# A change to a kernel

A Trainium2 kernel in raw Bass. Each change is traced through the code before it is run; then its result is given, and at the end why.

## The inputs

From the reference program:

~~~python
D_MODEL = 1024
BATCH = 1
SEQ = 256
DEPTH = 1
CHUNK = 64
Q_BLOCK = 128
HEAD_DIM = 64
D_MIX = D_MODEL
SB_HEADS = 8
SB_WIDTH = SB_HEADS * HEAD_DIM
RW_WIDTH = D_MIX - SB_WIDTH
RW_HEADS = RW_WIDTH // HEAD_DIM
DECAY_LORA = 64
AAA_LORA = 64
GATE_LORA = 128
RW_PROJ = 3 * RW_WIDTH + DECAY_LORA + AAA_LORA + GATE_LORA
PROJ_WIDTH = 3 * SB_WIDTH + RW_PROJ
D_FF = 2816
FFN_HALF = 0.5
RMS_EPS = 1e-6
LNX_EPS = 64e-5
GRID_W = 64
CTX_LEN = 256
EPS = 1e-6
N_HEADS = 8
HEAD_DIM_2 = D_MODEL // 16
QK_W = N_HEADS * 2 * HEAD_DIM_2
V_W = N_HEADS * 2 * HEAD_DIM_2
ATTN_SCALE = HEAD_DIM_2 ** -0.5
ROT_FREQS = HEAD_DIM_2 // 4
ROPE_BASE = 10000.0
LAMBDA_STD = 0.1
F_GROUPS = 4
F_GROUP_DIM = D_MODEL // 8
F_W = F_GROUPS * F_GROUP_DIM
Q_OFF = 0
K_OFF = Q_OFF + QK_W
V_OFF = K_OFF + QK_W
F_OFF = V_OFF + V_W
GA_OFF = F_OFF + F_W
GF_OFF = GA_OFF + D_MODEL
PROJ_W = GF_OFF + D_MODEL
N_GROUPS = 4
EXPERTS_PER_GROUP = 4
N_EXPERTS = N_GROUPS * EXPERTS_PER_GROUP
def setup_inputs(seed=0):
    out = dict(first_inputs(seed))
    for name, value in second_inputs(seed + 1).items():
        if name != "x":
            out[name + "_2"] = value
    return out
def setup_inputs(seed=0):
    import zlib
    import numpy as np
    out = dict(_drawn_inputs(seed))
    spreads = {}
    factors = {'sb_q_norm': 3.624,
     'sb_k_norm': 3.914,
     'rw_w2': 5.597,
     'rw_a0': 3.681,
     'rw_k_k': 4.615,
     'rw_k_a': 3.308,
     'rw_ln_w': 3.91,
     'rw_ln_b': 8.0,
     'norm_ffn2': 3.319,
     'b_mod_2': 3.524,
     'norm1_g_2': 8.0,
     'norm2_g_2': 6.545,
     'lam_q1_2': 64.0,
     'lam_k1_2': 64.0,
     'lam_q2_2': 5.192,
     'lam_k2_2': 4.702,
     'subln_g_2': 8.0,
     'b_router_group_2': 8.0,
     'b_router_expert_2': 8.0,
     'final_g_2': 8.106}
    for name, (base, spread) in spreads.items():
        noise = np.random.default_rng([zlib.crc32(name.encode()), seed]).standard_normal(out[name].shape)
        drawn = base * np.exp(spread * noise) if base else spread * noise
        out[name] = __import__('jax').numpy.asarray(drawn.astype(out[name].dtype))
    for name, factor in factors.items():
        out[name] = (out[name] * factor).astype(out[name].dtype)
    return out
~~~

## The kernel

This version passes the check below. Parts that the changes do not touch are left out, as marked.

~~~python
from contextlib import ExitStack
import numpy as np
import concourse.bass as bass
from concourse import mybir
P = 128
F32 = mybir.dt.float32
F32R = mybir.dt.float32r
U32 = mybir.dt.uint32
ACT = mybir.ActivationFunctionType
ALU = mybir.AluOpType
AX_X = mybir.AxisListType.X
T = 256
# ... lines 13 to 17 left out
HD = 64
CH = 64
# ... lines 20 to 30 left out
CONSTS = {}
# ... lines 32 to 39 left out
def constant_table():
    c = np.zeros((P, N_CONST), np.float64)
    def put(name, a):
        at, n = CONSTS[name]
# ... lines 44 to 50 left out
    strict = (i[:, None] < i[None, :]) * 1.0
# ... lines 52 to 69 left out
    kn = 2 * np.pi * (np.outer(tok, tok) % T) / T
# ... lines 71 to 99 left out
    for name, (at, n) in VEC_AT.items():
# ... lines 101 to 110 left out
    for name, (at, n) in ROW_AT.items():
# ... lines 112 to 116 left out
def build(nc, a, out):
    ctx = ExitStack()
    with ctx:
# ... lines 120 to 140 left out
        for what, count, tags in (("ss", 2, ("n1", "n2", "n3", "ctx", "n4", "n5", "n6")),
                                  ("root", 2, ("n1", "n2", "n3", "ctx", "n4", "n5", "n6")),
                                  ("scaled", 2, ("n1", "n2", "n3", "ctx", "n4", "n5")),
                                  ("turned", 4, ("n1", "n2", "n3", "ctx", "n4", "n5")),
                                  ("cols_a", 4, ("ctx", "n4", "n5")),
                                  ("cols_v", 4, ("ctx", "n4", "n5")),
# ... lines 147 to 151 left out
        for group, events in shared.items():
# ... lines 153 to 156 left out
        def S(name):
            group = base.get(name, (name, 0))[0]
            if group not in sems:
                sems[group] = ctx.enter_context(nc.semaphore(group))
            return sems[group]
        def W(name, n):
            before = base.get(name, (name, 0))[1]
            return S(name), n + before if before else n
        def sb(name, shape):
            return ctx.enter_context(nc.sbuf_tensor(name, shape, F32))
# ... lines 167 to 180 left out
        ps = ctx.enter_context(nc.psum_tensor("ps", [P, 8, 512], F32))
        def C(name):
            at, n = CONSTS[name]
            return cst[:, at:at + n]
        def V(name, i=0):
            at, _ = VEC_AT[name]
            return vec[:, at + i:at + i + 1]
        def A(blk, n=1024, off=0):
            return arena[:, blk * 1024 + off:blk * 1024 + off + n]
        def AR(blk, n=1024, off=0):
            return arena_r[:, blk * 1024 + off:blk * 1024 + off + n]
        def tiles(blk, k=4, n=T, off=0):
            return A(blk, k * n, off).rearrange("p (k n) -> p k n", k=k)
        ident, ones, head_mean = C("ident"), C("ones"), C("head_mean")
        def slot(n):
            return ring[:, (n % RING) * SLOT:(n % RING + 1) * SLOT]
        def cols(n):
# ... lines 198 to 210 left out
        def hi(n):
            if N_GATES <= n < N_FO:
                if (n - N_GATES) % 2:
                    past = CONSTS["causal"][0] + P
# ... lines 215 to 280 left out
        kk, sq, kf = tiles(13), tiles(14), tiles(15)
        arz = A(16, 4096).rearrange("p (q k c j n) -> p q k c j n", q=2, k=4, c=NCH, j=2)
        b_bar, k_bar, bonus = tiles(20), tiles(21), tiles(22)
        vz = A(0, 2048).rearrange("p (q t n) -> p q t n", q=2, t=TT)
        b_tok = A(13).rearrange("p (t n) -> p t n", t=TT)
        k_tok = A(10).rearrange("p (t n) -> p t n", t=TT)
        ab_t, rb_t, ak_t, rk_t = (A(j).rearrange("p (i n) -> p i n", n=CH) for j in (6, 7, 8, 9))
# ... lines 288 to 295 stand in the diff
            return ap.rearrange("p (b two n) -> p b two n", two=2, n=2 ** level)[:, :, odd, :]
        def blocks_of_8(ap, level, odd):
            return ap.rearrange("p i (b two n) -> p i b two n", two=2, n=2 ** level)[:, :, :, odd, :]
        level_a = [A(j).rearrange("p (i n) -> p i n", n=CH) for j in (20, 21)]
        rhs_z, u_z = (A(j).rearrange("p (q n) -> p q n", q=2) for j in (20, 21))
# ... lines 301 to 330 left out
        past = CONSTS["causal"][0] + P
        row_f, zero_blk = cst[0:1, past:past + 1044], cst[:, past + 1044:past + 1172]
        w_route = cst[:, past + 1172:past + 1332].rearrange("p (k n) -> p k n", k=KT)
        logits_t = cst[:, past + 1332:past + 1588]
# ... lines 335 to 344 left out
        pick_t = cst[:, past + 1588:past + 1844].rearrange("p (t n) -> p t n", t=TT)
# ... lines 346 to 348 left out
        EPS_COL, LNX_COL = C("eps")[:, 0:1], C("eps")[:, 1:2]
        def banks(b0):
            return ps[:, b0:b0 + 2, :].rearrange("p b (f n) -> p (b f) n", f=2)
# ... lines 352 to 361 left out
        def _(sp):
# ... lines 363 to 390 left out
            for i in range(24):
                vec_, part = divmod(i, 4)
# ... lines 393 to 411 left out
            def expert_pair(e0, it, first=False):
                def load_expert(m, src):
# ... lines 414 to 421 left out
                    sp.dma_start(exp_slot(m).rearrange("p (k n) -> p k n", k=src.shape[1]), src).then_inc(
# ... lines 423 to 433 left out
            sp.dma_start(gb[:, 0, :], a["rows"][:, 0:D].broadcast_to([P, D])).then_inc(S("final_gain"), 16)
# ... lines 435 to 445 left out
        def _(pool):
# ... lines 447 to 449 left out
            c0 = VEC_AT["c_2"][0]
            for r in range(2):
                pool.tensor_copy(c_pad[:, :, r], vec[:, c0 + 8 * r:c0 + 8 * r + 8]).then_inc(S("c_padded"), 1)
            pool.wait_ge(*W("w_used", N_FFN1 + 3 * FFC))
            pool.memset(r_scan, 1.0).then_inc(S("reset_ones"), 1)
# ... lines 455 to 465 stand in the diff
                        pool.wait_ge(*W("tt_added", 2 * (level - 2) + t + 1))
                    s8 = slice(8 * t, 8 * t + 8)
                    pool.tensor_tensor(level_a[level % 2][:, s8, :], ab_t[:, s8, :],
                                       C("levels")[:, level * CH:(level + 1) * CH].unsqueeze(1).broadcast_to(
                                           [P, 8, CH]), ALU.mult).then_inc(S("level_a"), 1)
            pool.wait_ge(*W("inv_x", 12))
# ... lines 472 to 474 left out
            for j in range(4):
                gates = mod_rows.rearrange("p (v n) -> p v n", n=256)[32 * j:32 * j + 1, 2:6:3, :]
                pool.tensor_tensor(gates, gates, gate_bias[32 * j:32 * j + 1, :, :], ALU.add).then_inc(
# ... lines 478 to 485 left out
        def _(pe):
# ... lines 487 to 490 left out
            def mm(out_, lhsT, rhs, start=True, stop=True, group=False):
                return pe.matmul(out_, lhsT, rhs, start=start, stop=stop, skip_group_check=group)
# ... lines 493 to 503 left out
            def mm3(out_, w, h, start=True, stop=True, group=False):
                for i, j in ((0, 0), (1, 0), (0, 1)):
                    m = pe.matmul(out_, w[i], h[j], start=start and i + j == 0, stop=stop and j == 1,
                                  skip_group_check=group)
                return m
            def ffn(n0, tag):
                def half(n, bank, it, first=False):
                    split_weight(n, it, 6)
                    for f in range(2):
                        for k in range(KT):
                            if first and f == 0:
                                pe.wait_ge(*W(tag_of_norm[tag] + "_lo", k + 1))
                            m = mm3(ps[:, bank, f * T:(f + 1) * T],
# ... lines 517 to 564 left out
            def mod_part(i):
                vec_, part = divmod(i, 4)
                weight(N_WMOD + i)
                if i == 0:
                    pe.wait_ge(*W("c_padded", 2))
                    pe.wait_ge(*W("gram_k_masked", 8))
                if i == 16:
                    pe.wait_ge(*W("mod_kept", 1))
                w = slot(N_WMOD + i).rearrange("p (k n) -> p k n", k=2)
                at_ = 256 * (vec_ % 2)
                for k in range(2):
                    for j in range(4):
                        m = mm(ps[32 * j:32 * j + 32, 6 + vec_ // 2 % 2, at_:at_ + 256], c_pad[:, 2 * part + k, :],
                               w[:, k, 256 * j:256 * j + 256], start=part == 0 and k == 0,
                               stop=part == 3 and k == 1, group=True)
                m.then_inc(S("w_used"), 1)
# ... lines 581 to 620 left out
            def four(b0, f, sem):
                for k in range(4):
                    m = f(ps[:, b0 + k // 2, (k % 2) * T:(k % 2 + 1) * T], k)
                    if k % 2:
                        m.then_inc(S(sem), 1)
# ... lines 626 to 636 left out
            four(4, lambda o, k: mm(o, lora_g[:, k * P:(k + 1) * P], s_g), "lora_g")
# ... lines 638 to 640 left out
            four(6, lambda o, k: mm(o, head_mean, sq[:, k, :]), "kk_ms")
# ... lines 642 to 645 left out
            four(4, lambda o, k: mm(o, head_mean, bonus[:, k, :]), "bonus_sum")
# ... lines 647 to 656 left out
            four(4, lambda o, k: mm(o, head_mean, sb_sq_q[:, k, :]), "q_ms")
# ... lines 658 to 667 left out
            four(6, lambda o, k: mm(o, head_mean, sb_sq_k[:, k, :]), "k_ms")
# ... lines 669 to 682 left out
            gram(b_bar, 0, 0, "gram_b")
            gram(b_bar, 1, 2, "gram_b")
            pe.wait_ge(*W("q_ready", 1))
            pe.wait_ge(*W("kn", 1))
            pe.wait_ge(*W("k_tok", 2))
            pe.wait_ge(*W("b_tok", 2))
# ... lines 689 to 749 stand in the diff
                            m = mm(ps[half, bank, h * CH:(h + 1) * CH], w[half, i, :], r[half, i, :])
                        else:
                            m = mm(ps[half, bank, h * CH // 2:(h + 1) * CH // 2], w[half, i, :],
                                   blocks_of(r[half, i, :], level, int(what == "tt")))
                m.then_inc(S("inv_" + what), 1)
            for level in range(6):
                for t in range(TT):
                    pe.wait_ge(*W("level_a", 2 * level + t + 1))
                    if level == 0:
                        pe.wait_ge(*W("inv_init", 2))
                        pe.wait_ge(*W("sb_expo", 4))
                    else:
# ... lines 762 to 770 stand in the diff
                    if level < 5:
                        pe.wait_ge(*W("t_added", 2 * level + t))
                        inv(level, t, "t")
                    pe.wait_ge(*W("tt_added", 2 * level + t))
                    inv(level, t, "tt")
            for c in range(NCH):
                t, base = c // 2, (c % 2) * CH
                rows_ = slice(base, base + CH)
# ... lines 779 to 781 left out
                for h in range(8):
                    o = ps[rows_, 0, h * CH:(h + 1) * CH]
                    if c:
                        mm(o, arz[:, h % 2, h // 2, c, 0, :], state[:, c % 2, h // 2, :], stop=False)
                    m = mm(o, ak_t[:, 8 * t + h, :], vz[:, c % 2, t, h * HD:(h + 1) * HD], start=c == 0)
                m.then_inc(S("rec_rhs"), 1)
                mod_part(16 + 2 * c)
                pe.wait_ge(*W("rhs_kept", c + 1))
                for h in range(8):
                    m = mm(ps[rows_, 1, h * CH:(h + 1) * CH], inv_tt[:, 8 * t + h, :],
                           rhs_z[:, c % 2, h * HD:(h + 1) * HD])
                m.then_inc(S("rec_u"), 1)
                mod_part(17 + 2 * c)
# ... lines 795 to 797 left out
                if c < NCH - 1:
                    for h in range(8):
                        o = ps[(h % 2) * HD:(h % 2 + 1) * HD, 4, (h // 2) * HD:(h // 2 + 1) * HD]
                        mm(o, b_tok[:, t, h * HD:(h + 1) * HD], u_z[:, c % 2, h * HD:(h + 1) * HD], stop=False)
                        m = mm(o, k_tok[:, t, h * HD:(h + 1) * HD], vz[:, c % 2, t, h * HD:(h + 1) * HD],
# ... lines 803 to 806 left out
                for h in range(8):
                    o = ps[(h % 2) * HD:(h % 2 + 1) * HD, 2 + c % 2, (h // 2) * CH:(h // 2 + 1) * CH]
                    if c:
                        mm(o, state[:, c % 2, h // 2, :], arz[:, h % 2, h // 2, c, 1, :], stop=False)
                    mm(o, u_z[:, c % 2, h * HD:(h + 1) * HD], rb_t[:, 8 * t + h, :], start=c == 0, stop=False)
                    m = mm(o, vz[:, c % 2, t, h * HD:(h + 1) * HD], rk_t[:, 8 * t + h, :], start=False)
                m.then_inc(S("rec_y"), 1)
            pe.wait_ge(*W("y_kept", 4))
            four(0, lambda o, k: mm(o, head_mean, y_rw[:, k, :]), "y_mean")
# ... lines 816 to 818 left out
            four(2, lambda o, k: mm(o, head_mean, sq[:, k, :]), "y_var")
# ... lines 820 to 872 left out
            def scores(h):
                pe.wait_ge(*W("roped_q", 4))
                pe.wait_ge(*W("roped_k", 4))
                for t in range(TT):
                    if h:
                        pe.wait_ge(*W("att_p", 2 * (2 * (h - 1) + t + 1)))
                    for i in range(2):
                        rows_ = slice(i * HD, (i + 1) * HD)
# ... lines 881 to 1095 left out
        def _(act):
            def f(out_, in_, func, **kw):
                return act.activation(out_, in_, func, **kw)
            def fetch(func):
                f(small[:, 70:71], EPS_COL, func)
            def norm(tag):
                for t in range(TT):
# ... lines 1103 to 1108 left out
                    f(rstd[:, t:t + 1], ssum[:, t:t + 1], ACT.Sqrt, scale=1.0 / D, bias=EPS_COL).then_inc(
                        S(tag + "_root"), 1)
            def norm_cols(tag, gain, shift=None, b0=0, c=1):
                for k in range(4, 8):
                    act.wait_ge(*W(tag + "_turned", k // 2 + 1))
                    f(hall[:, c, k, :], ps[:, b0 + k // 2, (k % 2) * T:(k % 2 + 1) * T], ACT.Identity,
                      scale=gain(k), bias=shift(k) if shift else 0.0).then_inc(S(tag + "_cols_a"), 1)
            def norm_cols_hi(tag, gain):
                for k in range(KT):
                    act.wait_ge(*W(tag + "_turned", k // 2 + 1))
                    f(h_hi[:, k, :], ps[:, 4 + k // 2, (k % 2) * T:(k % 2 + 1) * T], ACT.Copy,
                      scale=gain(k)).then_inc(S(tag + "_hi"), 1)
# ... lines 1121 to 1162 left out
            def high_in(j):
                n = N_WIN + j
                act.wait_ge(*W(f"w_in_slot{n % RING}", 16 * (n // RING + 1)))
                f(win_hi(j), cols(n), ACT.Copy).then_inc(S("win_hi"), 1)
# ... lines 1167 to 1177 left out
            def copy_out(j):
                act.wait_ge(*W("w_used", N_WIN + j + 1))
                bank = ps[:, j % 4, :].rearrange("p (f n) -> p f n", f=2)
# ... lines 1181 to 1192 left out
                f(o, bank, ACT.Copy).then_inc(S("win_copied"), 1)
# ... lines 1194 to 1199 left out
            for k in range(4):
                act.wait_ge(*W("lora_w", k // 2 + 1))
                f(sig_w[:, k, :], ps[:, 4 + k // 2, (k % 2) * T:(k % 2 + 1) * T], ACT.Sigmoid,
                  bias=V("rw_w0", k)).then_inc(S("sig_w"), 1)
            for k in range(4):
                act.wait_ge(*W("lora_a", k // 2 + 1))
                f(av[:, k, :], ps[:, 6 + k // 2, (k % 2) * T:(k % 2 + 1) * T], ACT.Sigmoid,
                  bias=V("rw_a0", k)).then_inc(S("sig_a"), 1)
            copy_out(2)
            act.wait_ge(*W("cum", 1))
            f(w_in_, cum, ACT.Exp, scale=-DECAY).then_inc(S("decays"), 1)
            f(w_inv, cum, ACT.Exp, scale=DECAY).then_inc(S("decays"), 1)
            act.wait_ge(*W("cum", 2))
            f(w_ex, sig_w, ACT.Exp, scale=-DECAY).then_inc(S("decays"), 1)
# ... lines 1214 to 1219 left out
            f(sq, kk, ACT.Square).then_inc(S("kk_sq"), 1)
# ... lines 1221 to 1228 left out
            f(sq, banks(6), ACT.Sqrt, scale=float(HD)).then_inc(S("kk_norm"), 1)
# ... lines 1230 to 1244 left out
            f(sb_sq_q, banks(4), ACT.Sqrt, bias=EPS_COL).then_inc(S("q_root"), 1)
            copy_out(10)
            act.wait_ge(*W("win_copied", 11))
            f(sb_sq_k, kn, ACT.Square).then_inc(S("k_sq"), 1)
# ... lines 1249 to 1253 left out
            f(sb_sq_k, banks(6), ACT.Sqrt, bias=EPS_COL).then_inc(S("k_root"), 1)
            copy_out(12)
            act.wait_ge(*W("arz", 4))
            for t in range(TT):
                act.wait_ge(*W("k_turned", t + 1))
                f(k_tok[:, t, :], ps[:, 6 + t, :], ACT.Copy).then_inc(S("k_tok"), 1)
            bias_at = ROW_AT["b_mod_2"][0]
            gate_rows = a["rows"][:, bias_at:bias_at + 6 * D].rearrange("o (g v n) -> o g v n", g=2, v=3)
# ... lines 1262 to 1305 stand in the diff
                    act.wait_ge(*W("inv_x", i + 1))
                    if level > 1:
                        act.wait_ge(*W("inv_tt", i - 3))
                        act.wait_ge(*W("inv_t", i - 3))
                    f(inv_x[:, 8 * t:8 * t + 8, :], ps[:, t, :].rearrange("p (i n) -> p i n", n=CH),
                      ACT.Copy).then_inc(S("x_kept"), 1)
            keep_mod(1)
            for c in range(NCH):
                rows_ = slice((c % 2) * CH, (c % 2 + 1) * CH)
                act.wait_ge(*W("rec_rhs", c + 1))
                act.wait_ge(*W("u_zero", 1))
                f(rhs_z[rows_, c % 2, :], ps[rows_, 0, :], ACT.Copy).then_inc(S("rhs_kept"), 1)
# ... lines 1318 to 1321 left out
            for j in range(2):
                act.wait_ge(*W("y_centred", j + 1))
                f(sq[:, 2 * j:2 * j + 2, :], y_c[:, 2 * j:2 * j + 2, :], ACT.Square).then_inc(S("y_sq"), 1)
            act.wait_ge(*W("y_var", 2))
            f(y_n, banks(2), ACT.Sqrt, bias=LNX_COL).then_inc(S("y_root"), 1)
# ... lines 1327 to 1337 left out
            norm_cols_hi("n3", lambda k: V("norm_ffn2", k))
            for t in range(TT):
# ... lines 1340 to 1342 left out
                f(small[:, 24 + t:25 + t], small[:, 22 + t:23 + t], ACT.Sqrt, scale=1.0 / D,
                  bias=EPS_COL).then_inc(S("ctx_root"), 1)
            def mod(j, k):
                return modc[:, 8 * j + k:8 * j + k + 1]
            def ctx_columns():
                act.wait_ge(*W("mod_cols", 3))
                act.wait_ge(*W("ctx_turned", 4))
                for k in range(4, 8):
                    f(ctx_h[:, k, :], ps[:, 4 + k // 2, (k % 2) * T:(k % 2 + 1) * T], ACT.Identity,
                      scale=mod(5, k), bias=mod(4, k)).then_inc(S("ctx_cols_a"), 1)
# ... lines 1353 to 1372 left out
            def keep_product(j):
# ... lines 1374 to 1383 left out
                elif j < 12:
                    f(v_all[:, :, (j - 8) * 256:(j - 7) * 256], banks(b0), ACT.Copy).then_inc(S("w2_copied"), 1)
# ... lines 1386 to 1392 left out
            def attend(h):
                for t in range(TT):
# ... lines 1395 to 1398 left out
                    for i in range(2):
                        f(probs[n % 4][:, i, :], ps[:, 4 + 2 * t + i, :], ACT.Exp, scale=HD ** -0.5,
                          bias=small[:, 28 + 2 * t + i:29 + 2 * t + i],
# ... lines 1402 to 1413 left out
            f(small[:, 32:34], ps[:, 1, 0:2], ACT.Exp).then_inc(S("lam_exp"), 1)
# ... lines 1415 to 1437 left out
            f(heads_rms, heads_ss, ACT.Sqrt, scale=1.0 / P, bias=EPS_COL).then_inc(S("heads_root"), 1)
# ... lines 1439 to 1443 left out
            def heads_high(j):
                act.wait_ge(*W("heads_turned", j + 1))
                f(heads_hi[:, 2 * j:2 * j + 2, :], halves(4 + j), ACT.Copy, scale=small[:, 44:45]).then_inc(
# ... lines 1447 to 1475 left out
            for t in range(TT):
# ... lines 1477 to 1479 left out
                f(rstd[:, t:t + 1], ssum[:, t:t + 1], ACT.Sqrt, scale=1.0 / D, bias=EPS_COL).then_inc(
# ... lines 1481 to 1488 left out
            for t in range(TT):
                act.wait_ge(*W("n5_inv", t + 1))
                f(xn[:, t, :].rearrange("q (c k p) -> q c k p", c=2, k=4),
                  x[:, t, :].rearrange("q (c p k) -> q c k p", c=2, k=4), ACT.Copy,
                  scale=rstd[:, t:t + 1]).then_inc(S("n5_scaled"), 1)
            fetch(ACT.Exp)
            act.wait_ge(*W("route_max", 1))
            f(rt(7, 8), rt(6, 8), ACT.Exp).then_inc(S("route_exp"), 1)
            act.wait_ge(*W("route_diff", 1))
            f(rt(9, 2), rt(24, 2), ACT.Exp).then_inc(S("route_exp"), 1)
            act.wait_ge(*W("rounds", 1))
            n_r = act.value_load(n_rounds[0:1, 0:1].bitcast(U32), min_val=1, max_val=4)
            def select():
                for k in range(4, 8):
                    f(h_sel[:, k, :], ps[:, 3, (k - 4) * P:(k - 3) * P], ACT.Identity, scale=mod(3, k),
                      bias=mod(2, k)).then_inc(S("h_sel_a"), 1)
# ... lines 1505 to 1515 left out
            for h in range(2):
                for t in range(TT):
# ... lines 1518 to 1522 left out
                    if h == 0:
                        f(half_mean[:, t:t + 1], halves_ss[:, t:t + 1], ACT.Identity, scale=1.0 / D,
                          bias=EPS_COL).then_inc(S("n6_mean"), 1)
                    else:
                        act.wait_ge(*W("n6_mean", t + 1))
                        f(rstd[:, t:t + 1], halves_ss[:, 2 + t:3 + t], ACT.Sqrt, scale=1.0 / D,
                          bias=half_mean[:, t:t + 1]).then_inc(S("n6_root"), 1)
        @block.vector
        def _(v):
            steps = [0]
            def link(ins):
                steps[0] += 1
                ins.then_inc(S("v_step"), 1)
                v.wait_ge(*W("v_step", steps[0]))
            stt, ts, tt = v.scalar_tensor_tensor, v.tensor_scalar, v.tensor_tensor
# ... lines 1538 to 1564 left out
            def add_rows(tag, used, scale):
                tile_0_of = {"x1_done": 1, "x2_done": 2, "x3_done": 3}
                for t in range(TT):
                    v.wait_ge(*(W("w_used", used) if t else W("tile_0", tile_0_of[tag])))
                    for h in range(2):
                        s = slice(h * 512, (h + 1) * 512)
                        stt(x[:, t, s], ps[:, 4 + 2 * t + h, :], scale, x[:, t, s], ALU.mult, ALU.add).then_inc(
# ... lines 1572 to 1603 left out
            ts(mu_rest, vec[:, VEC_AT["rw_mu"][0]:VEC_AT["rw_mu"][0] + 14], -1.0, 1.0, ALU.mult, ALU.add).then_inc(
# ... lines 1605 to 1609 left out
            def mod_columns():
                for q, r, j, gain in ((0, 0, 0, None), (0, 1, 4, None), (1, 0, 1, "norm1_g_2"),
# ... lines 1612 to 1626 left out
                    if gain:
                        g0 = VEC_AT[gain][0]
                        link(m)
                        stt(c_, c_, 1.0, vec[:, g0:g0 + 8], ALU.add, ALU.mult).then_inc(S("mod_cols"), 1)
# ... lines 1631 to 1640 left out
            ts(small[:, 20:21], V("sb_q_norm"), 0.125, None, ALU.mult).then_inc(S("q_gain"), 1)
# ... lines 1642 to 1655 left out
            v.tensor_tensor_scan(cum.rearrange("p k n -> p (k n)"), r_scan, sig_w.rearrange("p k n -> p (k n)"),
                                 0.0, ALU.mult, ALU.add).then_inc(S("cum"), 1)
# ... lines 1658 to 1662 left out
            for k in range(4):
                ts(kk[:, k, :], xk[:, k, :], V("rw_k_k", k), None, ALU.mult).then_inc(S("kk_raw"), 1)
# ... lines 1665 to 1668 left out
            link(stt(kf, kf, 1.0, xk, ALU.add, ALU.mult))
# ... lines 1670 to 1674 left out
            for k in range(4):
                m = stt(bonus[:, k, :], xr[:, k, :], V("rw_r_k", k), kf[:, k, :], ALU.mult, ALU.mult)
            m.then_inc(S("bonus_prod"), 1)
            v.wait_ge(*W("kk_norm", 1))
            link(ts(sq, sq, 1e-12, None, ALU.max))
            link(v.reciprocal(sq, sq))
            stt(kk, kk, 1.0, sq, ALU.mult, ALU.mult).then_inc(S("kk_unit"), 1)
# ... lines 1682 to 1691 left out
            for j, src, scale, w in ((0, kk, "neg_half", w_ex), (1, xr, "half", w_in_)):
                for q in range(2):
                    stt(arz[:, q, :, :, j, :].rearrange("p k c n -> p (k c) n"), chunks(src),
                        C(scale)[:, q:q + 1], chunks(w), ALU.mult, ALU.mult).then_inc(S("arz"), 1)
# ... lines 1696 to 1700 left out
            stt(bonus, banks(4), float(HD), xv, ALU.mult, ALU.mult).then_inc(S("bonus_v"), 1)
# ... lines 1702 to 1705 left out
            stt(q_sb, q_raw, small[:, 20:21], sb_sq_q, ALU.mult, ALU.mult).then_inc(S("q_ready"), 1)
            v.wait_ge(*W("arz", 4))
            for t in range(TT):
                v.wait_ge(*W("v_turned", t + 1))
                for q in range(2):
                    ts(vz[:, q, t, :], ps[:, 6 + t, :], C("half")[:, q:q + 1], None, ALU.mult).then_inc(
# ... lines 1712 to 1714 left out
            stt(kn, kn, V("sb_k_norm"), sb_sq_k, ALU.mult, ALU.mult).then_inc(S("kn"), 1)
            v.wait_ge(*W("w_end", 1))
            for sem, ab, rb, b0 in (("gram_b", ab_t, rb_t, 0), ("gram_k", ak_t, rk_t, 4)):
                for j in range(4):
                    v.wait_ge(*W(sem, j + 1))
                    src = ps[:, b0 + j, :].rearrange("p (i w n) -> p i w n", w=2, n=CH)
# ... lines 1721 to 1748 stand in the diff
                v.wait_ge(*W("inv_x", t + 1))
                tt(inv_t[:, s8, :], inv_t[:, s8, :], ps[:, t, :].rearrange("p (i n) -> p i n", n=CH),
                   ALU.add).then_inc(S("t_added"), 1)
                tt(inv_tt[:, s8, :], inv_tt[:, s8, :], level_a[0][:, s8, :], ALU.add).then_inc(S("tt_added"), 1)
            for level in range(1, 6):
                for t in range(TT):
                    i = 2 * level + t
                    s8 = slice(8 * t, 8 * t + 8)
# ... lines 1757 to 1767 stand in the diff
            for c in range(NCH):
                rows_ = slice((c % 2) * CH, (c % 2 + 1) * CH)
                v.wait_ge(*W("rec_u", c + 1))
                v.wait_ge(*W("u_zero", 1))
                v.tensor_copy(u_z[rows_, c % 2, :], ps[rows_, 1, :]).then_inc(S("u_kept"), 1)
                if c < NCH - 1:
                    v.wait_ge(*W("rec_state", c + 1))
                    sums = ps[:, 4, 0:256].rearrange("p (k n) -> p k n", k=4)
                    if c:
                        v.wait_ge(*W("rec_y", c))
                        link(tt(state_sum, sums, state[:, c % 2, :, :], ALU.add))
                        sums = state_sum
                    tt(state[:, (c + 1) % 2, :, :], sums, w_end[:, :, c].unsqueeze(2).broadcast_to([P, 4, HD]),
# ... lines 1781 to 1785 left out
            for k in range(4):
                m = ts(bonus[:, k, :], bonus[:, k, :], V("rw_ln_b", k), None, ALU.add)
# ... lines 1788 to 1791 left out
            for k in range(4):
                m = stt(y_c[:, k, :], y_c[:, k, :], V("rw_ln_w", k), g_rw[:, k, :], ALU.mult, ALU.mult)
# ... lines 1794 to 1797 left out
            tt(mix[1], y_n, bonus, ALU.add).then_inc(S("rw_out"), 1)
# ... lines 1799 to 1805 left out
            norm_cols_lo("n3", lambda k: V("norm_ffn2", k))
# ... lines 1807 to 1813 left out
            def ctx_columns():
                v.wait_ge(*W("mod_cols", 3))
                v.wait_ge(*W("ctx_turned", 4))
                for k in range(4):
                    ts(ctx_h[:, k, :], ps[:, 4 + k // 2, (k % 2) * T:(k % 2 + 1) * T], mod(5, k), mod(4, k), ALU.mult,
                       ALU.add).then_inc(S("ctx_cols_v"), 1)
# ... lines 1820 to 1832 left out
            ts(small[:, 44:45], V("subln_g_2"), 1.0 - LAM_INIT, None, ALU.mult).then_inc(S("head_gain"), 1)
            swap = list(range(16, 32)) + list(range(16))
            wide = lambda name: C(name).unsqueeze(1).broadcast_to([P, 2, T])
            for j in range(8):
# ... lines 1837 to 1844 left out
                if j < 4:
                    tt(k_all[:, 2 * j:2 * j + 2, T:2 * T], rope_raw[g], rope_sh[g], ALU.add).then_inc(
# ... lines 1847 to 1849 left out
                else:
                    tt(q_all[:, 2 * (j - 4):2 * (j - 4) + 2, :], rope_raw[g], rope_sh[g], ALU.add).then_inc(
# ... lines 1852 to 1856 left out
            def row_max(n):
# ... lines 1858 to 1861 left out
                ts(small[:, 28 + 2 * t:30 + 2 * t], mx, -HD ** -0.5, None, ALU.mult).then_inc(S("att_max"), 1)
            def combine(n):
# ... lines 1864 to 1873 left out
                stt(o, probs[n % 4][:, 1, :], s_[:, 1:2], o, ALU.mult, ALU.add).then_inc(S("att_a"), 1)
# ... lines 1875 to 1896 left out
            by_head = heads_rms.rearrange("p (t h) -> p t h", t=TT)
# ... lines 1898 to 1912 left out
            for c in range(2):
                v.wait_ge(*W("w_used", N_FO + c + 1))
                tt(y_mix[:, 4 * c:4 * c + 4, :], gf[:, 4 * c:4 * c + 4, :], banks(2 * c), ALU.mult).then_inc(
# ... lines 1916 to 1918 left out
            for c in range(4):
# ... lines 1920 to 1924 left out
                tt(y_mix[:, s2, :], y_mix[:, s2, :], ga[:, s2, :], ALU.add).then_inc(S("y_mix"), 1)
# ... lines 1926 to 1936 left out
            tt(shift_sum[0:1, :], shift_sum[0:1, :], row_f[:, 1024:1044], ALU.add).then_inc(S("route_shift"), 1)
            for t in range(TT):
                v.wait_ge(*(W("w_used", N_O2 + 4) if t else W("tile_0", 4)))
                for h in range(2):
                    s = slice(h * 512, (h + 1) * 512)
                    link(tt(gated[:, t, s], ps[:, 2 * t + h, :], gb[:, 0, s], ALU.mult))
                    tt(x[:, t, s], x[:, t, s], gated[:, t, s], ALU.add).then_inc(S("x4_done"), 1)
# ... lines 1944 to 2016 left out
            tt(rt(4), rt(13), rt(16), ALU.add).then_inc(S("chosen"), 1)
            v.tensor_reduce(r1(24), g8(8), AX_X, ALU.add).then_inc(S("route_diff"), 1)
# ... lines 2019 to 2024 left out
            tt(tab(pos_tab, 0), turned(rt(20)), turned(rt(21)), ALU.add).then_inc(S("tables"), 1)
# ... lines 2026 to 2039 left out
            def select():
                for k in range(4):
                    ts(h_sel[:, k, :], ps[:, 2, k * P:(k + 1) * P], mod(3, k), mod(2, k), ALU.mult,
                       ALU.add).then_inc(S("h_sel_v"), 1)
# ... lines 2044 to 2054 left out
            for r in range(1, 4):
                ts(tab(pos_tab, r), tab(pos_tab, 0), -float(SLOTS * r), None, ALU.add).then_inc(S("tables"), 1)
            ts(pos_tab[:, 128:136], C("iota")[:, 0:8], 0.0, None, ALU.mult).then_inc(S("tables"), 1)
# ... lines 2058 to 2071 left out
            ts(gate_tab[:, 128:136], C("iota")[:, 0:8], 0.0, None, ALU.mult).then_inc(S("tables"), 1)
# ... lines 2073 to 2111 left out
~~~

## The check

Each version is built for the chip and then run in the instruction-level simulator with its race detector on. The run must end, and the outputs must be finite and agree with the reference within bounds. A version can fail by a data race, a semaphore race, a deadlock, NaN or inf, wrong values, a read of memory that it has not written, or a refusal by the build. The simulator fills memory that was never written with NaN and refuses most reads of bytes that still belong to an earlier tile. The race detector takes semaphore waits and drains, with what follows from them, as order. Queue order serves between TensorE's matmuls and transposes, except in the row-tile case below; on another engine it does not order a compute instruction's write after an earlier compute instruction's read, whatever the distance. It also counts as data races, when nothing orders them, two engines on one PSUM bank and 32-partition quadrant, reads included; two matmuls from different row tiles of one tiling mode into one bank and quadrant; and two Pool instructions in which different Q7 cores both read or both write the same 16 partitions, the cores being counted from each operand's start partition. A wait on an engine's compute instruction covers its earlier compute instructions. Most reads of SBUF or PSUM bytes last written under another tensor's name are refused, padding included.

## Change 1, to the kernel above

~~~diff
--- before.py
+++ after.py
@@ -288,8 +288,10 @@
         q_raw, kn = tiles(23), tiles(24)
         v_sb = A(25).rearrange("p (t n) -> p t n", t=TT)
         q_sb = tiles(4)
-        sb_e, sb_sp, sb_att = ([A(j, 768).rearrange("p (h n) -> p h n", h=2) for j in js]
-                               for js in ((23, 20), (11, 21), (15, 3)))
+        sb_a = A(2, 2048).rearrange("p (g h q n) -> p g h q n", g=2, h=2, q=2)
+        sb_b = A(5).rearrange("p (g q h n) -> p g q h n", g=2, q=2, h=2)
+        z_a = ps[:, 2:6, :].rearrange("p (g h) (q n) -> p g h q n", g=2, q=2)
+        z_b = ps[:, 0:2, :].rearrange("p g (q h n) -> p g q h n", q=2, h=2)
         mix = [tiles(26), tiles(2)]
         inv_t, inv_tt, inv_x = (A(j).rearrange("p (i n) -> p i n", n=CH) for j in (23, 11, 15))
         def blocks_of(ap, level, odd):
@@ -455,11 +457,11 @@
             pool.wait_ge(*W("reset_ones", 1))
             pool.memset(r_scan.rearrange("p (c n) -> p c n", n=CH)[:, :, 0:1], 0.0).then_inc(S("reset_mask"), 1)
             pool.wait_ge(*W("gram_b_masked", 8))
-            pool.wait_ge(*W("sb_sum", 4))
             for m in (inv_t, inv_tt):
                 pool.tensor_copy(m, C("eye_st").unsqueeze(1).broadcast_to([P, 16, CH])).then_inc(S("inv_init"), 1)
-            pool.wait_ge(*W("sb_expo", 4))
             for level in range(6):
+                if level == 1:
+                    pool.wait_ge(*W("gram_k", 4))
                 for t in range(TT):
                     if level >= 2:
                         pool.wait_ge(*W("inv_x", 2 * (level - 2) + t + 1))
@@ -689,61 +691,54 @@
             gram(k_bar, 0, 4, "gram_k")
             gram(k_bar, 1, 6, "gram_k")
             def sb_scores(p):
-                g = p % 2
-                if p < 2:
-                    pe.wait_ge(*W("gram_b_masked", 4 * (p + 1)))
-                else:
-                    pe.wait_ge(*W("sb_expo", p - 1))
-                for h in range(2):
-                    rows_ = slice(h * HD, (h + 1) * HD)
-                    mm(ps[:, 2 * g + h, 0:256], kn[rows_, p, 0:P], q_sb[rows_, p, :], group=True)
-                for h in range(2):
-                    rows_ = slice(h * HD, (h + 1) * HD)
-                    m = mm(ps[:, 2 * g + h, 256:384], kn[rows_, p, P:T], q_sb[rows_, p, P:T], start=False,
+                g, q = divmod(p, 2)
+                if q == 0:
+                    pe.wait_ge(*(W("gram_k_masked", 4) if g else W("gram_b_masked", 8)))
+                for h in (0, 1):
+                    rows_, past = slice(h * HD, (h + 1) * HD), slice((1 - h) * HD, (2 - h) * HD)
+                    mm(z_a[:, g, h, q, :], kn[rows_, p, 0:P], q_sb[rows_, p, :], start=q == 0, group=True)
+                    m = mm(z_b[:, g, q, 1 - h, :], kn[past, p, P:T], q_sb[past, p, P:T], start=q == 0 and h == 0,
                            group=True)
                 m.then_inc(S("sb_z"), 1)
-            def sb_sums(p):
-                g = p % 2
-                pe.wait_ge(*W("sb_sp", p + 1))
-                for h in range(2):
-                    sp_ = sb_sp[g][:, h, :]
-                    mm(ps[:, 2 * g + h, 0:256], C("neg_tri"), sp_[:, 0:256], start=False, group=True)
-                    mm(ps[:, 2 * g + h, 128:256], C("neg_ones"), sp_[:, 256:384], start=False, group=True)
-                    m = mm(ps[:, 2 * g + h, 256:384], C("neg_tri"), sp_[:, 256:384], start=False, group=True)
+            def sb_sums_a(g):
+                pe.wait_ge(*W("sb_sp", 2 * g + 1))
+                for q in range(2):
+                    for h in range(2):
+                        mm(z_a[:, g, h, q, :], C("neg_tri"), sb_a[:, g, h, q, :], start=False, group=True)
+            def sb_sums_b(g):
+                pe.wait_ge(*W("sb_sp", 2 * g + 2))
+                for q in range(2):
+                    for h in range(2):
+                        sp_ = sb_b[:, g, q, h, :]
+                        mm(z_a[:, g, h, q, P:T], C("neg_ones"), sp_, start=False, group=True)
+                        m = mm(z_b[:, g, q, h, :], C("neg_tri"), sp_, start=False, group=True)
                 m.then_inc(S("sb_sum"), 1)
-            def sb_values(p):
-                g = p % 2
-                pe.wait_ge(*W("sb_att", p + 1))
-                if p == 0:
-                    pe.wait_ge(*W("gram_k_masked", 4))
-                for h in range(2):
-                    o = ps[h * HD:(h + 1) * HD, 4 + p // 2, (p % 2) * T:(p % 2 + 1) * T]
-                    v_ = v_sb[:, :, (2 * p + h) * HD:(2 * p + h + 1) * HD]
-                    mm(o, v_[:, 0, :], sb_att[g][:, h, 0:256], group=True)
-                    m = mm(o[:, P:T], v_[:, 1, :], sb_att[g][:, h, 256:384], start=False, group=True)
+            def sb_values(g):
+                for q in range(2):
+                    p = 2 * g + q
+                    pe.wait_ge(*W("sb_att", 2 * g + 2))
+                    for h in range(2):
+                        o = ps[h * HD:(h + 1) * HD, 2 + g, q * T:(q + 1) * T]
+                        v_ = v_sb[:, :, (2 * p + h) * HD:(2 * p + h + 1) * HD]
+                        mm(o, v_[:, 0, :], sb_a[:, g, h, q, :], group=True)
+                        m = mm(o[:, P:T], v_[:, 1, :], sb_b[:, g, q, h, :], start=False, group=True)
                 m.then_inc(S("sb_o"), 1)
-            sb_scores(0)
-            sb_scores(1)
-            for i in range(6):
+            for p in range(4):
+                sb_scores(p)
+            for i in range(7):
                 mod_part(i)
-            for p in range(4):
-                sb_sums(p)
-                mod_part((6, 7, 10, 11)[p])
-                if p >= 1:
-                    sb_values(p - 1)
-                if p + 2 < 4:
-                    sb_scores(p + 2)
-                if p == 1:
-                    mod_part(8)
-                    mod_part(9)
-            sb_values(3)
-            pe.wait_ge(*W("sbo_sq", 2))
-            four(2, lambda o, k: mm(o, head_mean, sq[:, k, :]), "sbo_ms")
+            sb_sums_a(0)
+            sb_sums_b(0)
+            mod_part(7)
+            sb_sums_a(1)
+            sb_sums_b(1)
+            sb_values(0)
+            sb_values(1)
             def inv(level, t, what):
                 for h in range(8):
                     i = 8 * t + h
-                    w, r, bank = {"x": (level_a[level % 2], inv_t, t), "t": (inv_tt, inv_x, 2),
-                                  "tt": (inv_x, inv_tt, 3)}[what]
+                    w, r, bank = {"x": (level_a[level % 2], inv_t, t), "t": (inv_tt, inv_x, 4),
+                                  "tt": (inv_x, inv_tt, 5)}[what]
                     for q in range(2):
                         half = slice(q * CH, (q + 1) * CH)
                         if what == "x":
@@ -762,9 +757,14 @@
                         pe.wait_ge(*W("t_added", 2 * level + t - 1))
                     inv(level, t, "x")
                 if level == 0:
+                    pe.wait_ge(*W("sbo_sq", 2))
+                    four(4, lambda o, k: mm(o, head_mean, sq[:, k, :]), "sbo_ms")
+                    mod_part(8)
+                    mod_part(9)
                     pe.wait_ge(*W("sbo_root", 1))
-                if level >= 2:
-                    mod_part(10 + level)
+                else:
+                    for i in ((10,), (11,), (12,), (13,), (14, 15))[level - 1]:
+                        mod_part(i)
                 for t in range(TT if level else 0):
                     pe.wait_ge(*W("x_kept", 2 * level + t - 1))
                     pe.wait_ge(*W("tt_added", 2 * level + t - 1))
@@ -1262,44 +1262,37 @@
             for j in range(4):
                 act.dma_start(gate_bias[32 * j:32 * j + 1, :, :],
                               gate_rows[:, :, 2, 256 * j:256 * (j + 1)]).then_inc(S("gate_bias"), 16)
-            def sb_exp(p):
-                g = p % 2
-                z = ps[:, 2 * g:2 * g + 2, 0:384]
-                act.wait_ge(*W("sb_z", p + 1))
-                if p == 0:
-                    act.wait_ge(*W("gram_k", 4))
-                if p >= 2:
-                    act.wait_ge(*W("sb_sp", p - 1))
-                f(sb_e[g], z, ACT.Abs).then_inc(S("sb_abs"), 1)
-                act.wait_ge(*W("sb_abs", p + 1))
-                f(sb_e[g], sb_e[g], ACT.Exp, scale=-1.0).then_inc(S("sb_exp"), 1)
-            def sb_log(p):
-                g = p % 2
-                act.wait_ge(*W("sb_exp", p + 1))
-                f(sb_e[g], sb_e[g], ACT.Ln, bias=1.0).then_inc(S("sb_ln"), 1)
-            def sb_weights(p):
-                g = p % 2
-                act.wait_ge(*W("sb_expo", p + 1))
-                f(sb_att[g], sb_att[g], ACT.Exp).then_inc(S("sb_att"), 1)
+            def sb_exp(g):
+                act.wait_ge(*(W("sb_size", 2) if g else W("sb_abs", 1)))
+                f(sb_a[:, g], sb_a[:, g], ACT.Exp, scale=-1.0).then_inc(S("sb_exp"), 1)
+                act.wait_ge(*W("sb_size", 2 * g + 1))
+                f(sb_b[:, g], sb_b[:, g], ACT.Exp, scale=-1.0).then_inc(S("sb_exp"), 1)
+            def sb_log(g):
+                for j, part in enumerate((sb_a[:, g], sb_b[:, g])):
+                    act.wait_ge(*W("sb_exp", 2 * g + j + 1))
+                    f(part, part, ACT.Ln, bias=1.0).then_inc(S("sb_ln"), 1)
+            def sb_weights(g):
+                for j, part in enumerate((sb_a[:, g], sb_b[:, g])):
+                    act.wait_ge(*W("sb_expo", 2 * g + j + 1))
+                    f(part, part, ACT.Exp).then_inc(S("sb_att"), 1)
             def keep_mod(b):
                 act.wait_ge(*W("w_used", N_WMOD + 8 * (b + 1)))
                 f(mod_rows[:, 512 * b:512 * (b + 1)], ps[:, 6 + b % 2, :], ACT.Copy).then_inc(S("mod_kept"), 1)
-            for p in range(4):
-                if p >= 2:
-                    sb_weights(p - 2)
-                sb_exp(p)
-                if p % 2:
-                    sb_log(p - 1)
-                    sb_log(p)
-            sb_weights(2)
-            sb_weights(3)
+            act.wait_ge(*W("sb_z", 2))
+            f(sb_a[:, 0], z_a[:, 0], ACT.Abs).then_inc(S("sb_abs"), 1)
+            sb_exp(0)
+            sb_exp(1)
+            sb_log(0)
+            sb_log(1)
+            sb_weights(0)
+            sb_weights(1)
             for j in range(2):
-                act.wait_ge(*W("sb_o", 2 * j + 2))
-                f(sq[:, 2 * j:2 * j + 2, :], ps[:, 4 + j, :].rearrange("p (f n) -> p f n", f=2),
+                act.wait_ge(*W("sb_o", j + 1))
+                f(sq[:, 2 * j:2 * j + 2, :], ps[:, 2 + j, :].rearrange("p (f n) -> p f n", f=2),
                   ACT.Square).then_inc(S("sbo_sq"), 1)
             keep_mod(0)
             act.wait_ge(*W("sbo_ms", 2))
-            f(kn, banks(2), ACT.Sqrt, bias=EPS_COL).then_inc(S("sbo_root"), 1)
+            f(kn, banks(4), ACT.Sqrt, bias=EPS_COL).then_inc(S("sbo_root"), 1)
             for level in range(1, 6):
                 for t in range(TT):
                     i = 2 * level + t
@@ -1721,28 +1714,40 @@
                     for w, o, mask in ((0, ab, "strict"), (1, rb, "incl")):
                         tt(o[:, 4 * j:4 * j + 4, :], src[:, :, w, :],
                            C(mask).unsqueeze(1).broadcast_to([P, 4, CH]), ALU.mult).then_inc(S(sem + "_masked"), 1)
-            both = lambda name: C(name).unsqueeze(1).broadcast_to([P, 2, 384])
-            def sb_softplus(p):
-                g = p % 2
-                v.wait_ge(*W("sb_ln", p + 1))
-                link(stt(sb_sp[g], ps[:, 2 * g:2 * g + 2, 0:384], 0.0, sb_e[g], ALU.max, ALU.add))
-                tt(sb_sp[g], sb_sp[g], both("causal"), ALU.mult).then_inc(S("sb_sp"), 1)
-            def sb_exponent(p):
-                g = p % 2
-                v.wait_ge(*W("sb_sum", p + 1))
-                if p >= 2:
-                    v.wait_ge(*W("sb_o", p - 1))
-                stt(sb_att[g], ps[:, 2 * g:2 * g + 2, 0:384], 0.0, both("causal_add"), ALU.min,
-                    ALU.add).then_inc(S("sb_expo"), 1)
-            for p in (0, 2):
-                sb_softplus(p)
-                sb_softplus(p + 1)
-                sb_exponent(p)
-                sb_exponent(p + 1)
+            fours = lambda m: m.unsqueeze(1).broadcast_to([P, 4, m.shape[1]])
+            strict, add = fours(C("causal")[:, 0:P]), C("causal_add")
+            def sb_size(z, o):
+                link(v.tensor_copy(o, z))
+                stt(o, z, -1.0, o, ALU.mult, ALU.max).then_inc(S("sb_size"), 1)
+            def sb_softplus(g):
+                v.wait_ge(*W("sb_ln", 2 * g + 1))
+                flat = lambda m: m.rearrange("p h q n -> p (h q) n")
+                link(stt(flat(sb_a[:, g]), flat(z_a[:, g]), 0.0, flat(sb_a[:, g]), ALU.max, ALU.add))
+                corner = flat(sb_a[:, g])[:, :, 0:P]
+                tt(corner, corner, strict, ALU.mult).then_inc(S("sb_sp"), 1)
+                v.wait_ge(*W("sb_ln", 2 * g + 2))
+                link(stt(flat(sb_b[:, g]), flat(z_b[:, g]), 0.0, flat(sb_b[:, g]), ALU.max, ALU.add))
+                tt(flat(sb_b[:, g]), flat(sb_b[:, g]), strict, ALU.mult).then_inc(S("sb_sp"), 1)
+            def sb_exponent(g):
+                v.wait_ge(*W("sb_sum", g + 1))
+                flat = lambda m: m.rearrange("p h q n -> p (h q) n")
+                stt(flat(sb_a[:, g]), flat(z_a[:, g]), 0.0, fours(add[:, 0:T]), ALU.min, ALU.add).then_inc(
+                    S("sb_expo"), 1)
+                stt(flat(sb_b[:, g]), flat(z_b[:, g]), 0.0, fours(add[:, T:T + P]), ALU.min, ALU.add).then_inc(
+                    S("sb_expo"), 1)
+            v.wait_ge(*W("sb_z", 2))
+            sb_size(z_b[:, 0], sb_b[:, 0])
+            v.wait_ge(*W("sb_z", 4))
+            sb_size(z_a[:, 1], sb_a[:, 1])
+            sb_size(z_b[:, 1], sb_b[:, 1])
+            sb_softplus(0)
+            sb_softplus(1)
+            sb_exponent(0)
+            sb_exponent(1)
             def sb_out(k):
                 v.wait_ge(*W("sbo_root", 1))
                 link(v.reciprocal(kn[:, k, :], kn[:, k, :]))
-                stt(mix[0][:, k, :], banks(4)[:, k, :], V("sb_out_norm", k), kn[:, k, :], ALU.mult,
+                stt(mix[0][:, k, :], banks(2)[:, k, :], V("sb_out_norm", k), kn[:, k, :], ALU.mult,
                     ALU.mult).then_inc(S("sb_out"), 1)
             for t in range(TT):
                 s8 = slice(8 * t, 8 * t + 8)
@@ -1757,11 +1762,11 @@
                     if level < 5:
                         v.wait_ge(*W("inv_t", i - 1))
                         cols = blocks_of_8(inv_t[:, s8, :], level, 0)
-                        tt(cols, cols, ps[:, 2, 0:256].rearrange("p (i b n) -> p i b n", i=8, n=2 ** level),
+                        tt(cols, cols, ps[:, 4, 0:256].rearrange("p (i b n) -> p i b n", i=8, n=2 ** level),
                            ALU.add).then_inc(S("t_added"), 1)
                     v.wait_ge(*W("inv_tt", i - 1))
                     cols = blocks_of_8(inv_tt[:, s8, :], level, 1)
-                    tt(cols, cols, ps[:, 3, 0:256].rearrange("p (i b n) -> p i b n", i=8, n=2 ** level),
+                    tt(cols, cols, ps[:, 5, 0:256].rearrange("p (i b n) -> p i b n", i=8, n=2 ** level),
                        ALU.add).then_inc(S("tt_added"), 1)
                 if level < 5:
                     sb_out(level - 1)
~~~

### Trace

1. Hunks in order.
- Views: `sb_e, sb_sp, sb_att` go. `sb_a` is `A(2, 2048)` and `sb_b` is `A(5)`. `z_a` covers PSUM banks 2 to 5 and `z_b` covers banks 0 and 1.
- Pool: the waits on `sb_sum` 4 and `sb_expo` 4 go, and a wait on `gram_k` 4 is added at level 1.
- TensorE: scores, sums and values are regrouped. `inv` "t" and "tt" move to banks 4 and 5.
- TensorE level loop: `sbo_ms` moves to banks 4 and 5 at level 0, and the `mod_part` calls are redistributed.
- ScalarE: Abs remains for `z_a[:, 0]` only. Exp, Ln and the second Exp are now one per part and group.
- VectorE: `sb_size` is new. Softplus and exponent run per group. `sb_out` reads `banks(2)`.
- VectorE level loop: reads move from banks 2 and 3 to banks 4 and 5.

2. Shapes. `sb_a` needs 2·2·2·256 = 2048 elements and `sb_b` needs 2·2·2·128 = 1024. `z_a[:, g, h, q, :]` is bank 2+2g+h, columns 256q to 256q+255. `z_b[:, g, q, h, :]` is bank g, columns 128(2q+h) onward, 128 wide. For p=0, h=0 the operands of `mm(z_b[...], kn[past, p, P:T], q_sb[past, p, P:T]` give a 128×128 result. All sizes fit.

3. Scores, bank entry. For p=0 the wait is `gram_b_masked` 8, which covers the reads of banks 0 to 3. For p=2 it is `gram_k_masked` 4, which is two mask operations for each of j=0 and j=1, so banks 4 and 5 are read out. Both group entries are ordered against the VectorE readers.

4. Scores, `has_written`. In bank 0, `start=q == 0 and h == 0` clears the bits at p=0, h=0. The three later pieces have disjoint columns and clear bits, so they overwrite. In bank 2, q=0 starts and q=1 overwrites clear columns. The values are right in program order.

5. Scores, row tiles by hand for p=0 (g=0, q=0).
- h=0: `rows_` is 0:64 and writes bank 2. `past` is 64:128 and writes bank 0, columns 128:256.
- h=1: `rows_` is 64:128 and writes bank 3. `past` is 0:64 and writes bank 0, columns 0:128.

Does bank 0 receive two row tiles? Yes. One matmul contracts partitions 64:128 and the other 0:64, both with K=64 and 128 output partitions. That is one tiling mode and all four quadrants. The removed code gave head h its own bank `2 * g + h`, so one bank held only one row tile.

6. Is anything between those two that orders them? The list is M2 (rows 64, bank 0), M3 (rows 64, bank 3), M4 (rows 0, bank 0). M2 to M3 share a row tile, but M3 to M4 cross row tiles. There is no `wait_ge` inside the h loop, and the only increment is on the last `m`, `then_inc(S("sb_z"), 1)`. The check accepts TensorE queue order except across row tiles of one tiling mode that write one bank and quadrant. The Trainium skill's PSUM page says different row tiles may not access one bank at the same time and that software must synchronise them. It also reports a collision error for such writes even within one bank × quadrant. Disjoint columns do not help, since the rule is by bank and quadrant.

7. The middle trip, p=1 (g=0, q=1), has no wait because `if q == 0` is false. M4 of p=0 (rows 0, bank 0) is followed by M2 of p=1 (rows 64, bank 0, columns 384:512), again unordered. For p=2 and p=3 the same pairs fall in bank 1. The last trip, p=3, writes rows 64 and then rows 0 into bank 1. So every trip has an unordered pair. The interleaving of M3 keeps the pair from being adjacent, but supplies no order.

8. `z_a` under the same question: bank 2+2g+h always takes rows 64h onward, for both q. One row tile per bank, so that side is clean.

9. Sums. `sb_sums_a(0)` waits `sb_sp` 1 and `sb_sums_b(0)` waits `sb_sp` 2. K is 128 throughout. `sb_sp` 2 follows the VectorE reads of banks 2, 3 and 0. `sb_sums_a(0)` could touch banks 2 and 3 while VectorE reads bank 0, which are different banks. For g=1 the banks are 4, 5 and 1. `sb_sp` 1 itself comes after both softplus operations on `sb_a[:, 0]`, because of `link` and same-engine coverage.

10. ScalarE against VectorE. Abs reads banks 2 and 3 after `sb_z` 2. `sb_size` for group 0 reads bank 0. TensorE then writes banks 4, 5 and 1 for p=2 and p=3. These banks do not meet. `sb_exp(0)` waits `sb_abs` 1 and `sb_size` 1; `sb_exp(1)` waits `sb_size` 2 and 3. The counts match three `sb_size` increments. `sb_ln` reaches 4 and `sb_sp` waits for each count, so the chain closes.

11. Values. `sb_values(0)` waits `sb_att` 2, which follows `sb_expo` 2, so `z_a[:, 0]` has been read from banks 2 and 3. Group 0 writes bank 2 and group 1 writes bank 3. K=128, and the two heads lie in different output quadrants. The second q's start clears bits of a finished sum only. `sb_o` reaches 2, as ScalarE waits `j + 1`.

12. Inverse. Level 0 "x" uses banks 0 and 1 after `sb_expo` 4, which covers the last read of `z_b`. `four(4, ...)` waits `sbo_sq` 2, later than `sb_expo` 4, so banks 4 and 5 are free. `sbo_root` then guards "t" and "tt" in banks 4 and 5. `sb_out` reads banks 2 and 3 and ends at level 4, before `tt_added` of level 5 and therefore before the recurrence's `rec_y`.

13. Pool. `level_a[0]` is block 20 (`b_bar`), after `gram_b_masked` 8; `level_a[1]` is block 21 (`k_bar`), after `gram_k` 4. Other readers of blocks 2, 3, 5, 11, 15 and 23 are partly left out and are not judged. The `mod_part` indices still cover 0 to 15, once each and in order.

14. Weighing. Most of the regrouping closes. The `z_b` writes do not: matmuls from partitions 64:128 and 0:64 enter bank 0, then bank 1, in the same quadrants with no semaphore between them, on every schedule. The values would probably come out right, and no wait cycle appears. The expected first failure is a reported data race between TensorE matmuls in `sb_scores`.

Verdict before the run: it fails with a data race (chance of passing: 9 in 100).

### Result

The version failed with a data race.

~~~text
PsumBankConflict: PSUM bank conflict (core 0): PE WRITE(ps) and the earlier PE WRITE(ps) both use PSUM bank 0, partitions 0-31, and nothing orders them: the earlier instruction is PE instruction #2094 and engine PE is only synchronized with PE instructions through #2060. PSUM collision: two Tensor Engine matmuls from different row tiles (stationary operands at SBUF partitions 64 and 0, tiling mode 64x128) write the same PSUM bank quadrant (partitions 0-127 and 0-127) without ordering. The PE array runs different row tiles of one tiling mode concurrently; on trn2 this is NRT error 1004 (PSUM_COLLISION) at 4 or more fp32 columns per matmul and silently wrong sums at 1-2 columns.
Prior Instruction I-2398 :  PE Matmult out=[dt.float32@ps_set+128:[[4096, 128], [1, 128]]] in=[dt.float32@arena_set+1773696:[[27648, 64], [1, 128]], dt.float32@arena_set+1794176:[[27648, 64], [1, 128]]] start_tensor_calc=True stop_tensor_calc=True tile_size=(64, 128) tile_position=(64, 0) 
Current Instruction I-2400 :  PE Matmult out=[dt.float32@ps_set:[[4096, 128], [1, 128]]] in=[dt.float32@arena_set+4224:[[27648, 64], [1, 128]], dt.float32@arena_set+24704:[[27648, 64], [1, 128]]] start_tensor_calc=False stop_tensor_calc=True tile_size=(64, 128) tile_position=(0, 0)  update:S[sb_z]++1
~~~

## Trying a fix

Steps 5 and 6 found it: instructions I-2398 (row tile 64, bank 0 columns 128:256) and I-2400 (row tile 0, columns 0:128) are M2 and M4 of p=0. Grouping by head, with a wait on `sb_z` between heads, orders every such pair, bank 1's included.

~~~diff
--- before.py
+++ after.py
@@ -692,11 +692,14 @@
             gram(k_bar, 1, 6, "gram_k")
             def sb_scores(p):
-                g, q = divmod(p, 2)
-                if q == 0:
+                g, h = divmod(p, 2)
+                rows_ = slice(h * HD, (h + 1) * HD)
+                if h:
+                    pe.wait_ge(*W("sb_z", p))
+                else:
                     pe.wait_ge(*(W("gram_k_masked", 4) if g else W("gram_b_masked", 8)))
-                for h in (0, 1):
-                    rows_, past = slice(h * HD, (h + 1) * HD), slice((1 - h) * HD, (2 - h) * HD)
-                    mm(z_a[:, g, h, q, :], kn[rows_, p, 0:P], q_sb[rows_, p, :], start=q == 0, group=True)
-                    m = mm(z_b[:, g, q, 1 - h, :], kn[past, p, P:T], q_sb[past, p, P:T], start=q == 0 and h == 0,
+                for q in range(2):
+                    k = 2 * g + q
+                    mm(z_a[:, g, h, q, :], kn[rows_, k, 0:P], q_sb[rows_, k, :], start=q == 0, group=True)
+                    m = mm(z_b[:, g, q, h, :], kn[rows_, k, P:T], q_sb[rows_, k, P:T], start=q == 0 and h == 0,
                            group=True)
                 m.then_inc(S("sb_z"), 1)
~~~

Each call now uses one row tile; calls 1 and 3 wait for `sb_z` 1 and 3, the completed row-0 halves. Other engines wait only for 2 and 4, which still mean whole groups. Each bank's first matmul still clears its bits, and later disjoint columns overwrite. No semaphore or storage is added. The remaining risk is a second fault that the first stop hid, likely in arena blocks whose other users are left out. Chance of passing: 80 in 100.

The patched version passed the check.

The pass confirms that the waits order the row tiles in banks 0 and 1; the patched version was not run on a chip. The patch cures the fault and keeps both the packing of `z_b` and the grouping by `g`. It gives up any overlap of the two heads' matmuls within a group, also those into `z_a`, whose two heads already had separate banks. No similar place shows in the printed lines.

## Why change 1 failed

The PSUM page of the Trainium skill lets different row tiles of one mode into a bank and quadrant only with synchronisation by software. Before the change, bank `2 * g + h` held one head, so one row tile.

A chip is exposed: these writes are 128 columns wide, and that page gives error 1004 from 4. Whether the pair, with a matmul between, overlaps in time there is not known.

The trace in hindsight. The forecast was right. Step 5 decided it by pairing the two row tiles in bank 0, step 6 found no wait between them, and step 7 extended the pair to bank 1. Step 14's "values would probably come out right" is a guess that the failing run left untested, because the check stopped at the first pair. The patched version differs only in `sb_scores`, so its pass shows that the check found no fault in the hunks it left alone. Step 13 left the other users of the reused blocks unjudged, resting on left-out lines; the patched version uses the same blocks and passed.

To carry over. When a change repacks PSUM outputs of matmuls that run in different row tiles, which may start at partition 0, 32, 64 or 96, list the row tile that enters each bank and quadrant. Two different row tiles of one tiling mode there need something that orders them, such as a semaphore wait, or else separate banks or quadrants, even on disjoint columns.
